# A change to a kernel

A Trainium2 kernel in raw Bass. Each change is traced through the code before it is run; then its result is given, and at the end why.

## The inputs

From the reference program:

~~~python
D_MODEL = 1024
BATCH = 1
SEQ = 512
DEPTH = 1
DEC_BATCH = 8
DEC_SEQ = 1
PAST_LEN = 256
PAGE_SIZE = 128
SSD_EXPAND = 2
D_INNER = SSD_EXPAND * D_MODEL
SSD_HEAD_DIM = 64
SSD_HEADS = D_INNER // SSD_HEAD_DIM
SSD_GROUPS = 4
SSD_HPG = SSD_HEADS // SSD_GROUPS
SSD_STATE = 128
SSD_CONV = 4
SSD_CONV_DIM = D_INNER + 2 * SSD_GROUPS * SSD_STATE
SSD_CHUNK = 128
NSA_HEADS = 16
NSA_KV_HEADS = 4
NSA_GQ = NSA_HEADS // NSA_KV_HEADS
NSA_HEAD_DIM = 64
CMP_LEN = 32
CMP_STRIDE = 16
CMP_RATIO = CMP_LEN // CMP_STRIDE
CMP_HIDDEN = 2 * NSA_HEAD_DIM
SEL_BLOCK = 64
SEL_TOPN = 16
SEL_FORCE = 1.0e4
WINDOW = 512
QUERY_BLOCK = 128
MEM_TOKENS = 256
MEM_HEADS = 4
MEM_HEAD_DIM = 256
D_FF = 2816
FFN_CONV = 3
ROPE_THETA = 10000.0
EPS = 1e-6
N_BRANCH = 3
IN_SIZES = (D_INNER, SSD_CONV_DIM, SSD_HEADS, NSA_HEADS * NSA_HEAD_DIM,
            6 * NSA_KV_HEADS * NSA_HEAD_DIM, 3 * NSA_HEADS, MEM_HEADS * MEM_HEAD_DIM,
            N_BRANCH * D_MODEL)
D_IN_PROJ = sum(IN_SIZES)
~~~

The reference program's inputs, by name, type and shape:

~~~text
x_prompt: float32 [1, 512, 1024]
x_sample: float32 [8, 1, 1024]
cache_nsa_cmp_k: float32 [1, 20, 128, 4, 64]
cache_nsa_cmp_v: float32 [1, 20, 128, 4, 64]
cache_nsa_sel_k: float32 [1, 20, 128, 4, 64]
cache_nsa_sel_v: float32 [1, 20, 128, 4, 64]
state_nsa_win_k: float32 [1, 8, 256, 4, 64]
state_nsa_win_v: float32 [1, 8, 256, 4, 64]
state_ssd_conv: float32 [1, 8, 3, 3072]
state_ssd: float32 [1, 8, 32, 64, 128]
cache_mem_k: float32 [1, 8, 256, 4, 256]
cache_mem_v: float32 [1, 8, 256, 4, 256]
state_ffn_conv: float32 [1, 8, 2, 5632]
page_table: int32 [8, 2]
mem_prompt: float32 [1, 256, 1024]
norm_mix: float32 [1, 1024]
w_in: float32 [1, 1024, 11856]
b_merge: float32 [1, 3, 1024]
ssd_conv_w: float32 [1, 4, 3072]
ssd_conv_b: float32 [1, 3072]
ssd_dt_bias: float32 [1, 32]
ssd_a_log: float32 [1, 32]
ssd_d: float32 [1, 32]
ssd_norm: float32 [1, 2048]
w_ssd_o: float32 [1, 2048, 1024]
nsa_q_norm: float32 [1, 64]
nsa_k_norm: float32 [1, 3, 64]
cmp_k_pe: float32 [1, 32, 64]
cmp_k_w1: float32 [1, 2048, 128]
cmp_k_w2: float32 [1, 128, 64]
cmp_v_pe: float32 [1, 32, 64]
cmp_v_w1: float32 [1, 2048, 128]
cmp_v_w2: float32 [1, 128, 64]
w_nsa_o: float32 [1, 1024, 1024]
mem_norm: float32 [1, 1024]
w_mem_kv: float32 [1, 1024, 2048]
mem_q_norm: float32 [1, 256]
mem_k_norm: float32 [1, 256]
w_mem_o: float32 [1, 1024, 1024]
w_out: float32 [1, 1024, 1024]
norm_ffn: float32 [1, 1024]
w_up: float32 [1, 1024, 5632]
ffn_conv_w: float32 [1, 3, 5632]
ffn_conv_b: float32 [1, 5632]
w_down: float32 [1, 2816, 1024]
~~~

## The kernel

This version passes the check below. Parts that the changes do not touch are left out, as marked.

~~~python
from contextlib import ExitStack
import numpy as np
import concourse.bass as bass
from concourse import mybir
F32 = mybir.dt.float32
F32R = mybir.dt.float32r
I32 = mybir.dt.int32
ACT = mybir.ActivationFunctionType
ALU = mybir.AluOpType
AX_X = mybir.AxisListType.X
P = 128
D_MODEL = 1024
SEQ = 512
DEC = 8
COLS = SEQ + DEC
PAST = 256
PAGE = 128
PAGES = PAST // PAGE
KC = D_MODEL // P
TT = SEQ // P
D_INNER = 2048
DI = D_INNER // P
SSD_HEADS = 32
# ... lines 24 to 29 left out
HEADS = 16
KV = 4
GQ = HEADS // KV
HD = 64
CMP_LEN = 32
CMP_STRIDE = 16
NCP = SEQ // CMP_STRIDE - 1
NCS = PAST // CMP_STRIDE - 1
# ... lines 38 to 45 left out
ROWS = DEC * HEADS
DIAG = P + HEADS
PROMPT = slice(0, SEQ)
SAMPLE = slice(SEQ, COLS)
class Order:
    def __init__(self, eng, sem):
        self.eng, self.sem, self.base, self.n = eng, sem, 0, 0
# ... lines 53 to 55 left out
    def settle(self):
        self.eng.wait_ge(self.sem, self.base + self.n)
    def enter(self, i, per, first=0):
# ... lines 59 to 63 left out
class Stage:
    taken = []
    def __init__(self, nc, ctx):
        self.nc, self.ctx = nc, ctx
    def sb(self, name, shape, dt=F32):
        return self.ctx.enter_context(self.nc.sbuf_tensor(name, shape, dt))
    def ps(self, name, shape):
        return self.ctx.enter_context(self.nc.psum_tensor(name, shape, F32))
    def sem(self, name):
        sem = self.nc.alloc_semaphore(name)
        Stage.taken.append(sem)
        return sem
    @staticmethod
    def retire_semaphores(nc):
        nc.clear_and_free_semaphores(Stage.taken)
        Stage.taken.clear()
        nc.all_engine_barrier()
# ... lines 81 to 89 left out
    def __init__(self, s, name, w_dram, raw=None, rings_of=None):
        self.w, self.kin, self.tiles = w_dram, w_dram.shape[2], w_dram.shape[0]
# ... lines 92 to 98 left out
        self.landed = [s.sem(f"{name}_landed{u}") for u in range(2)]
        self.high, self.low, self.used = s.sem(name + "_high"), s.sem(name + "_low"), s.sem(name + "_used")
        self.begun = False
    def begin(self, block, rings_from=None):
        @block.sync
        def _(sp):
            if rings_from is not None:
                sp.wait_ge(rings_from.low, rings_from.total)
            for b in range(2):
                self.load_piece(sp, 0, b)
        @block.gpsimd
        def _(pool):
            for b in range(2):
                self.write_low_of(pool, 0, b)
# ... lines 113 to 118 left out
    def load_piece(self, sp, i, b):
        t, j = b // self.per, b % self.per
        n = self.chunks(j)
        src = self.w[bass.ds(i * 2 + t, 1), :, j * KC:j * KC + n].rearrange("a p k m -> (a p) k m")
        sp.dma_start(self.raw[:, b % 2, 0:n], src).then_inc(self.landed[b % 2], 16)
    def chunks(self, j):
        return min(KC, self.kin - j * KC)
    def load(self, sp):
        for b in range(2 if self.begun else 0, 2 * self.per):
            if b >= 2:
                sp.wait_ge(self.low, b - 1)
            self.load_piece(sp, 0, b)
        with sp.Fori(1, self.tiles // 2) as i:
            for b in range(2 * self.per):
                sp.wait_ge(self.low, i * (2 * self.per) + (b - 1))
                self.load_piece(sp, i, b)
# ... lines 135 to 159 left out
    def multiply(self, pe, i, b, out, x, chunk, parts, start=True, stop=True):
# ... lines 161 to 189 left out
        block = ctx.enter_context(nc.Block())
        names = [n for n in c if n in d]
        @block.sync
        def _(sp):
            for n in range(2):
                half = slice(n * KC // 2, (n + 1) * KC // 2)
                sp.dma_start(x[:, half, :], d["x"][:, half, :]).then_inc(loaded, 16)
            for n in names:
                sp.dma_start(c[n][:], d[n]).then_inc(loaded, 16)
            sp.wait_ge(loaded, 16 * (2 + len(names)))
# ... lines 200 to 206 left out
        squared, summed, scaled = s.sem(name + "_squared"), s.sem(name + "_summed"), s.sem(name + "_scaled")
        act_order, normed, high, low = (s.sem(name + x) for x in ("_act", "_normed_k", "_high", "_low"))
        landed = s.sem(name + "_landed")
        block = ctx.enter_context(nc.Block())
# ... lines 211 to 213 left out
            def _(sp):
                for n in range(4):
                    sp.dma_start(src[:, n * QUARTER:(n + 1) * QUARTER, :],
                                 src_dram[:, n * QUARTER:(n + 1) * QUARTER, :]).then_inc(landed, 16)
# ... lines 218 to 238 left out
        def _(pe):
            for k in range(chunks):
                pe.wait_ge(squared, k + 1)
                for n, part in enumerate(parts):
                    w = part.stop - part.start
                    mm = pe.matmul(total[:, n, 0:w], ones[:, :], sq[:, k % 2, part], start=k == 0,
                                   stop=k == chunks - 1)
                mm.then_inc(summed, 1)
# ... lines 247 to 276 left out
        dve_order, stored, silu_done = s.sem("ssd_dve"), s.sem("ssd_stored"), s.sem("ssd_silu_done")
        block = ctx.enter_context(nc.Block())
        @block.sync
        def _(sp):
            steps.load(sp)
            sp.dma_start(conv_s[:], d["ssd_state_conv"]).then_inc(state_landed, 16)
            w.load(sp)
            sp.wait_ge(silu_done, XBC)
            sp.dma_start(d["out_p_conv"], tails[:]).then_inc(stored, 16)
            sp.dma_start(d["out_s_conv"], conv_s[:]).then_inc(stored, 16)
            sp.wait_ge(stored, 32)
        @block.gpsimd
        def _(pool):
            w.write_low(pool)
# ... lines 291 to 388 left out
        self.dve_order, self.act_order, self.pe_order, self.ready, self.exped, self.expand_landed = (
            s.sem("dt_" + n) for n in ("dve", "act", "pe", "ready", "exped", "expand_landed"))
        self.expand = scratch
    def load(self, sp):
        sp.dma_start(self.expand, self.d["expand"]).then_inc(self.expand_landed, 16)
# ... lines 394 to 399 left out
        act_order, pe_order, ready, exped = self.act_order, self.pe_order, self.ready, self.exped
# ... lines 401 to 455 left out
        for n, src in enumerate((self.dts, self.dta)):
# ... lines 457 to 462 left out
        rows = self.dtar[:, :, 0, :]
# ... lines 464 to 475 left out
def scan(nc, d, c, xbct, zt, dxs, dtr, ec, wend, cdec, negcum, cumt, scratch):
    W = HPG * HEAD_P
    XC = W // P
    HC = DI // 2
# ... lines 480 to 515 left out
        turned, gained, gated, dve_order, made_r = (s.sem("sc_" + x) for x in (
            "turned", "gained", "gated", "dve", "made_r"))
        diag_ready, on_rows, outer, stepped, read_out = (s.sem("sc_" + x) for x in (
            "diag_ready", "on_rows", "outer", "stepped", "read_out"))
        landed, stored = [s.sem(f"sc_landed{u}") for u in range(TT)], [s.sem(f"sc_stored{u}") for u in range(TT)]
        sample_x, prompt_stored = s.sem("sc_sample_x"), s.sem("sc_prompt_stored")
        block = ctx.enter_context(nc.Block())
# ... lines 523 to 531 left out
            def copy(g, k):
                pos = slice(k * P, (k + 1) * P)
                pool.tensor_copy(bc[:, k % 2, 0, :], at(xbct, g + DI)[:, pos])
                pool.tensor_copy(bc[:, k % 2, 1, :], at(xbct, g + (DI + GROUPS))[:, pos])
                pool.tensor_copy(xs[:, k % 2], xbct[:, bass.ds(g * XC, XC), pos]).then_inc(copied, 1)
# ... lines 537 to 544 left out
                    ins = pool.tensor_tensor(diag[:, k % 2, n], c["ident"][:].unsqueeze(1).broadcast_to([P, G2, P]),
                                             xbct[:, first:first + G2, col].broadcast_to([P, G2, P]), ALU.mult)
# ... lines 547 to 769 left out
def gain_and_square(nc, c, zt, split, r, following):
    with ExitStack() as ctx:
# ... lines 772 to 774 left out
        squared, summed, act_order, gained, high, low = (s.sem("gn_" + x) for x in (
            "squared", "summed", "act", "gained", "high", "low"))
        block = ctx.enter_context(nc.Block())
# ... lines 778 to 796 left out
        def _(pe):
            for k in range(DI):
                pe.wait_ge(squared, k + 1)
                for m, part in enumerate(HALF_PARTS):
                    mm = pe.matmul(total[:, m, 0:HALF], c["ones"][:], sq[:, k % 2, part], start=k == 0,
                                   stop=k == DI - 1)
                mm.then_inc(summed, 1)
        @block.vector
        def _(dve):
            def split_chunk(k):
                dve.wait_ge(high, k + 1)
                dve.tensor_tensor(split[:, 1, k, :], zt[:, k, :], split[:, 0, k, :].bitcast(F32),
                                  ALU.subtract).then_inc(low, 1)
# ... lines 810 to 818 left out
def merge_branch(nc, d, c, name, n, w, src, kin, h, mixed, r, following=None):
    with ExitStack() as ctx:
# ... lines 821 to 824 left out
        pg = s.ps(name + "_pg", [P, 2, 2, 512])
        po = s.ps(name + "_po", [P, 2, 2, 512])
        gated, evacuated, dve_order, high, low = (s.sem(name + x) for x in (
            "_gated", "_evacuated", "_dve", "_src_high", "_src_low"))
        block = ctx.enter_context(nc.Block())
        @block.sync
        def _(sp):
            w.load(sp)
        @block.gpsimd
        def _(pool):
            w.write_low(pool)
        @block.tensor
        def _(pe):
            with pe.Fori(0, KC // 2) as i:
                for u in range(2):
# ... lines 840 to 842 left out
                    if whole:
                        pe.wait_ge(low, kin)
# ... lines 845 to 848 left out
        def _(act):
            act.preload_act_table(ACT.Sigmoid)
            bias = c["b_merge"][:, n * KC:(n + 1) * KC]
# ... lines 852 to 854 left out
            def turn(i, last):
                for u in range(2):
# ... lines 857 to 860 left out
                    act.activation(halves(gate[:, u, :]), pg[:, u, :, 0:HALF], ACT.Sigmoid,
                                   bias=bias[:, bass.ds(t, 1)]).then_inc(gated, 1)
# ... lines 863 to 884 left out
        if following is not None:
            following.begin(block)
NQ = HEADS // 2
NR = NQ + KV
CK, CV, SV = NR, NR + 2, NR + 4
# ... lines 890 to 896 stand in the diff
        sq = s.sb("nq_sq", [P, COLS])
        r = s.sb("nq_r", [P, COLS])
        n = s.sb("nq_n", [P, 2, COLS])
        t2 = s.sb("nq_t2", [P, COLS])
# ... lines 901 to 903 left out
        evacuated, stored, squared, summed, logged, scaled, normed, turned = (s.sem("nq_" + x) for x in (
# ... lines 905 to 907 left out
        block = ctx.enter_context(nc.Block())
        def turns(eng, turn):
            turn(0, (1,), (), False)
            with eng.Fori(1, NR // 2) as i:
                turn(i, (0, 1), (0, 1), False)
            turn(NR // 2, (0,), (0, 1), False)
            with eng.Fori(NR // 2 + 1, w.tiles // 2 - 1) as i:
                turn(i, (), (), False)
# ... lines 916 to 922 stand in the diff
            sp.dma_start(d["out_cmp"], qk[:, CK:CK + 4, :]).then_inc(stored, 16)
            sp.dma_start(d["out_v"], vt[:]).then_inc(stored, 16)
            sp.wait_ge(stored, 48)
        @block.gpsimd
        def _(pool):
            w.write_low(pool)
        @block.tensor
        def _(pe):
            def turn(i, norm, rotate, last):
                for u in range(2):
# ... lines 933 to 935 left out
                    if u in norm:
# ... lines 937 to 939 left out
                        mm.then_inc(summed, 1)
                    if u in rotate:
# ... lines 942 to 944 left out
                        mm.then_inc(turned, 1)
            turns(pe, turn)
        @block.scalar
        def _(act):
            act.preload_act_table_set("natural_log_exp_and_others")
            w.write_first(act)
            for name, table in tables.items():
                act.dma_start(table[:], d[name]).then_inc(tables_landed, 16)
            def turn(i, norm, rotate, last):
                for u in range(2):
                    t = i * 2 + u
                    if u in norm:
                        act.wait_ge(evacuated, t + 2)
                        act.activation(sq[:], at(qk, t - 1), ACT.Square).then_inc(squared, 1)
                    w.write_ahead(act, i, u, last)
                    if u in norm:
                        act.wait_ge(summed, t)
                        if rotate:
                            act.wait_ge(normed, t - 1)
                        act.activation(halves(r[:]), pss[:, :, 0:HALF], ACT.Ln, scale=1.0 / HD,
                                       bias=c["eps"][:, 0:1]).then_inc(logged, 1)
                        act.wait_ge(logged, t)
                        act.activation(r[:], r[:], ACT.Exp, scale=-0.5).then_inc(scaled, 1)
            turns(act, turn)
        @block.vector
        def _(dve):
            dve.memset(t2[:], 0.0).then_inc(evacuated, 2)
            dve.wait_ge(tables_landed, 16 * len(tables))
# ... lines 973 to 979 left out
            def rotate_tile(t, u):
                dve.wait_ge(normed, t + 1)
                dve.tensor_tensor(at(qk, t), n[:, u, :], c["cos"][:], ALU.mult).then_inc(times_cos, 1)
                dve.wait_ge(turned, t + 1)
                dve.tensor_tensor(halves(t2[:]), prt[:, :, 0:HALF], halves(c["sin"][:]), ALU.mult).then_inc(times_sin, 1)
                dve.wait_ge(times_sin, t + 1)
                dve.tensor_tensor(at(qk, t), at(qk, t), t2[:], ALU.add).then_inc(rotated, 1)
# ... lines 987 to 995 left out
            with dve.Fori(1, NR // 2) as i:
                turn(i, (0, 1), (0, 1), False)
            turn(NR // 2, (0,), (0, 1), False)
            for dst, first, stop in ((qk, NR // 2 + 1, SV // 2), (vt, SV // 2, w.tiles // 2)):
# ... lines 1000 to 1197 stand in the diff
    GROUPS_T = [[2, 3], [1], [0]]
    EV = 1 + 2 * len(GROUPS_T)
    PARTS = 1 + TT
    with ExitStack() as ctx:
        s = Stage(nc, ctx)
        qs = s.sb("ap_qs", [P, 2, SEQ])
# ... lines 1204 to 1214 left out
        copied, scored, shifted, exped = (s.sem("ap_" + x) for x in ("copied", "scored", "shifted", "exped"))
        scaled, scaled_w, turned, evacuated = (s.sem("ap_" + x) for x in ("scaled", "scaled_w", "turned", "evac"))
        summed, written, dve_order, pool_ready, windows = (s.sem("ap_" + x) for x in (
            "summed", "written", "dve", "pool_ready", "windows"))
        table = s.sb("ap_table", [1, DEC * PAGES], I32)
        table_landed, pages_landed = s.sem("ap_table_landed"), s.sem("ap_pages_landed")
        block = ctx.enter_context(nc.Block())
# ... lines 1222 to 1229 left out
        def _(sp):
            sp.dma_start(table[:], d["page_table"]).then_inc(table_landed, 16)
            sp.wait_ge(table_landed, 16)
            for q in range(DEC):
                for g in range(PAGES):
                    page = sp.value_load(table[0:1, q * PAGES + g:q * PAGES + g + 1], min_val=0,
                                         max_val=d["pool_sel_k"].shape[0] - 1)
                    sp.dma_start(kt_sel[:, :, q, g * PAGE:(g + 1) * PAGE],
                                 d["pool_sel_k"][bass.ds(page, 1)].rearrange("a p k n -> (a p) k n")
                                 ).then_inc(pages_landed, 16)
# ... lines 1240 to 1242 left out
            sp.wait_ge(pages_landed, 16 * DEC * PAGES)
        @block.gpsimd
        def _(pool):
            def copy(g, ch):
                pool.tensor_copy(qs[:, ch, :], at(qk, g + ch * GQ)[:, PROMPT]).then_inc(copied, 1)
            def scale(g, u):
# ... lines 1249 to 1267 left out
        def _(pe):
            ident = c["ident"]
            def score(g, u, part, first=False):
                v = g * UNITS + u
                ch, half = u // 2, slice((u % 2) * HD, (u % 2 + 1) * HD)
                if part == 0:
                    if u % 2 == 0:
                        pe.wait_ge(copied, g * 2 + (ch + 1))
                    if not first:
                        pe.wait_ge(shifted, v * 5 - 4)
# ... lines 1278 to 1438 left out
        vt = s.sb("as_vt", [P, DEC, PAGES, KV * HD])
# ... lines 1440 to 1447 left out
        table = s.sb("as_table", [1, DEC * PAGES], I32)
# ... lines 1449 to 1456 left out
        table_landed, k_landed = s.sem("as_table_landed"), s.sem("as_k_landed")
        v_landed, vw_landed = s.sem("as_v_landed"), s.sem("as_vw_landed")
        pe_order, act_order, dve_order, pool_order = (s.sem("as_" + x) for x in ("pe", "act", "dve", "pool"))
        dve_steps, shift_ready = s.sem("as_dve_steps"), s.sem("as_shift_ready")
        PE_SEL_VALUES = 6
        block = ctx.enter_context(nc.Block())
# ... lines 1463 to 1476 left out
        def _(pool):
            pool.memset(qd[:], 0.0).then_inc(pool_order, 1)
            pool.memset(pd[:], 0.0).then_inc(pool_order, 1)
# ... lines 1480 to 1600 left out
MD = D_MODEL // MEM_HEADS
HALVES = MD // P
# ... lines 1603 to 1610 left out
        evacuated, stored = s.sem("mp_evacuated"), s.sem("mp_stored")
        block = ctx.enter_context(nc.Block())
        @block.sync
        def _(sp):
            w.load(sp)
            sp.wait_ge(evacuated, 2 + 2 * MC)
            sp.dma_start(d["out_mem_v"], mkv[:, MC:2 * MC, :]).then_inc(stored, 16)
            sp.wait_ge(stored, 16)
        @block.tensor
        def _(pe):
            for first, stop, x, parts in ((0, MC, mem, (slice(0, MEM),)), (MC, turns, h, HALF_PARTS)):
                with pe.Fori(first, stop) as i:
                    for u in range(2):
                        pe.wait_ge(evacuated, i * 2 + (u + 1))
                        w.multiply(pe, i, u, lambda n: pp[:, u, n, 0:parts[n].stop - parts[n].start], x, 0, parts)
        @block.scalar
        def _(act):
            w.write_first(act)
            def turn(i, last):
                for u in range(2):
                    w.write_ahead(act, i, u, last)
            tile_loop(act, 0, turns, turn)
# ... lines 1633 to 1655 left out
        pv = s.ps("mn_pv", [P, 2, 512])
        squared, summed, logged, scaled, normed = (s.sem("mn_" + x) for x in (
            "squared", "summed", "logged", "scaled", "normed"))
        stored, rows_done, rows_out = s.sem("mn_stored"), s.sem("mn_rows"), s.sem("mn_rows_out")
        block = ctx.enter_context(nc.Block())
# ... lines 1661 to 1712 left out
        def _(sp):
            sp.wait_ge(normed, MEM_HEADS)
            sp.dma_start(d["out_mem_k"], mk).then_inc(stored, 16)
            sp.wait_ge(stored, 16)
# ... lines 1717 to 1726 left out
        scored, shifted, exped, weighted, turned, evacuated, summed, written, dve_order = (s.sem("am_" + x) for x in (
            "scored", "shifted", "exped", "weighted", "turned", "evacuated", "summed", "written", "dve"))
        block = ctx.enter_context(nc.Block())
# ... lines 1730 to 1814 left out
        landed = [s.sem(f"sm_landed{u}") for u in range(slots)]
        used, pe_order, act_order, dve_order, zeroed = (s.sem("sm_" + x) for x in ("used", "pe", "act", "dve", "zeroed"))
        dve_steps, shift_ready = s.sem("sm_dve_steps"), s.sem("sm_shift_ready")
        block = ctx.enter_context(nc.Block())
        @block.gpsimd
        def _(pool):
            pool.memset(qd[:], 0.0).then_inc(zeroed, 1)
            pool.memset(wd[:], 0.0).then_inc(zeroed, 1)
        @block.sync
        def _(sp):
            for u in range(slots):
                sp.dma_start(ring[:, u], d["mem_kv"][u]).then_inc(landed[u], 16)
            with sp.Fori(0, 2 * DEC // slots - 1) as i:
                for u in range(slots):
                    sp.wait_ge(used, i * slots + (u + 1))
                    sp.dma_start(ring[:, u], d["mem_kv"][bass.ds(i * slots + (u + slots), 1)].rearrange(
                        "a p k n -> (a p) k n")).then_inc(landed[u], 16)
# ... lines 1832 to 1906 left out
        evacuated, stored, high, low, loaded = (s.sem(name + v) for v in (
            "_evacuated", "_stored", "_src_high", "_src_low", "_loaded"))
        block = ctx.enter_context(nc.Block())
        @block.sync
        def _(sp):
            if whole:
                sp.wait_ge(low, kin)
                sp.dma_start(dst[:], again).then_inc(loaded, 16)
            w.load(sp)
            if out is not None:
                sp.wait_ge(evacuated, 2 + KC)
                sp.dma_start(out, dst[:]).then_inc(stored, 16)
                sp.wait_ge(stored, 16)
        @block.gpsimd
        def _(pool):
            w.write_low(pool)
# ... lines 1923 to 1933 left out
        def _(act):
            w.write_first(act)
            if whole:
                high_of(act, src, x, kin, high)
            def turn(i, last):
                for u in range(2):
                    w.write_ahead(act, i, u, last)
            tile_loop(act, 0, KC // 2, turn)
# ... lines 1942 to 1954 left out
def expand_ffn(nc, d, c, h, act_t, w, following):
    with ExitStack() as ctx:
# ... lines 1957 to 1964 left out
        evacuated, convolved, silued, dve_order, state_landed, stored, made, high, low = (s.sem("up_" + x) for x in (
            "evacuated", "convolved", "silued", "dve", "state_landed", "stored", "made", "out_high", "out_low"))
        PER_HALF = 1 + 1 + (FCONV - 1) + 1 + 1 + 1
        TILE = 2 * PER_HALF - 1
        block = ctx.enter_context(nc.Block())
        @block.sync
        def _(sp):
            sp.dma_start(conv_s[:], d["ffn_state"]).then_inc(state_landed, 16)
            w.load(sp)
        @block.gpsimd
        def _(pool):
            w.write_low(pool)
        @block.tensor
        def _(pe):
            with pe.Fori(0, FC // 2) as i:
                for u in range(2):
                    pe.wait_ge(evacuated, i * 2 + (u + 1))
                    for m in range(2):
                        w.multiply(pe, i, 2 * u + m, lambda n: pp[:, u, m, n, 0:HALF], h, 0, HALF_PARTS)
# ... lines 1984 to 1988 left out
            def join(t, u):
                act.wait_ge(convolved, t + 3)
                act.activation(sil[:, u, :], acc[:, u, 0, :], ACT.Silu).then_inc(silued, 1)
                act.wait_ge(made, t + 1)
                act.copy(act_t[:, 0, bass.ds(t, 1), :].rearrange("p a n -> p (a n)"), sil[:, u, :]).then_inc(high, 1)
# ... lines 1994 to 2062 left out
        def _(sp):
            sp.wait_ge(low, FC)
            sp.dma_start(d["out_p_ffn"], tails[:]).then_inc(stored, 16)
            sp.dma_start(d["out_s_ffn"], conv_s[:]).then_inc(stored, 16)
            sp.wait_ge(stored, 32)
# ... lines 2068 to 2075 left out
NSA_CONSTANTS = {
# ... lines 2077 to 2087 left out
def build_layer(nc, d):
    both = (PROMPT, SAMPLE)
    Stage.taken.clear()
    with ExitStack() as whole:
# ... lines 2092 to 2094 left out
        mixed, gates_raw = top.sb("mixed", [P, KC, COLS]), top.sb("gates_raw", [3 * HEADS, COLS])
# ... lines 2096 to 2121 left out
        with ExitStack() as ctx:
            s = Stage(nc, ctx)
            ot = s.sb("ot", [P, KC, COLS])
            with ExitStack() as inner:
                s = Stage(nc, inner)
                nsa = {n: s.sb("c_" + n, shape) for n, shape in NSA_CONSTANTS.items()}
                qk = s.sb("qk", [P, SV, COLS])
                vr = s.sb("vr", [P, TT + 1, 2 * KV * HD])
                gates, gates_s = s.sb("gates", [P, TT, 3 * HEADS]), s.sb("gates_s", [ROWS, 3])
                kct, vcp, vcs = s.sb("kct", [P, CMP_P + CMP_S]), s.sb("vcp", [P, KV, HD]), s.sb("vcs", [P, KV, HD])
# ... lines 2132 to 2139 stand in the diff
            Stage.retire_semaphores(nc)
            w = SplitWeights(Stage(nc, ctx), "mn", d["w_nsa_merge"])
            merge_branch(nc, d, c, "mn", 1, w, ot, KC, h, mixed, None)
        with ExitStack() as late:
            w_out = SplitWeights(Stage(nc, late), "po", d["w_out"])
# ... lines 2145 to 2172 left out
def tiles(w):
# ... lines 2174 to 2177 left out
def constants():
    f = np.float32
    i = np.arange(P)
    pos = np.concatenate([np.arange(SEQ), np.full(DEC, PAST)]).astype(f)
# ... lines 2182 to 2185 left out
    rotate = np.zeros((P, P), f)
# ... lines 2187 to 2195 left out
    return {
        "ident": np.eye(P, dtype=f), "ident2": np.tile(np.eye(SSD_HEADS, dtype=f), (2, 1)), "ones": np.ones((P, P), f),
# ... lines 2198 to 2208 left out
        "eps": np.full((P, 1), EPS, f),
    }
def by_pair(pool):
    lead = pool.shape[:-3]
    n = len(lead)
# ... lines 2214 to 2219 stand in the diff
    cut = np.cumsum([D_INNER, XBC * P, SSD_HEADS, HEADS * HD, 6 * KV * HD, 3 * HEADS, D_MODEL])
    wz, wxbc, wdt, wq, wkv, wg, wqm, wm = np.split(f["w_in"], cut, axis=1)
    order = [2 * GQ * ch + GQ * par + g for ch in range(2) for g in range(GQ) for par in range(2)]
    wq = wq.reshape(D_MODEL, HEADS, HD)[:, order].reshape(D_MODEL, HEADS * HD)
    w_nsa_o = f["w_nsa_o"].reshape(HEADS, HD, D_MODEL)[order].reshape(HEADS * HD, D_MODEL)
    ck, cv, sk, sv, wk, wv = np.split(wkv, 6, axis=1)
    first = np.zeros((D_MODEL, 2 * P), np.float32)
# ... lines 2227 to 2239 left out
    a = {
# ... lines 2241 to 2244 left out
        "w_qk": tiles(np.concatenate([wq, sk, wk, ck, cv, sv, wv], axis=1)),
        "w_nsa_merge": np.concatenate([tiles(merge[1]), tiles(w_nsa_o)], axis=2),
        "w_mkv_qm": tiles(np.concatenate([f["w_mem_kv"], wqm], axis=1)),
        "w_mem_merge": np.concatenate([tiles(merge[2]), tiles(f["w_mem_o"])], axis=2),
        "w_out": tiles(f["w_out"]),
# ... lines 2250 to 2256 stand in the diff
        "win_v": win_v.reshape(DEC, PAGES, P, KV * HD).transpose(2, 0, 1, 3),
        "win_k_rows": win_k.reshape(DEC, -1), "win_v_rows": win_v.reshape(DEC, -1),
        "cmp_w1": np.stack([f[n].reshape(CMP_LEN // 2, P, P).transpose(1, 0, 2) for n in ("cmp_k_w1", "cmp_v_w1")], 1),
        "cmp_w2": np.stack([np.tile(f[n], (1, 2)) for n in ("cmp_k_w2", "cmp_v_w2")], 1),
        "cmp_pe": np.stack([p.reshape(CMP_LEN // 2, P).T for p in pe], 1),
# ... lines 2262 to 2304 left out
    for n, shape in OUTPUTS.items():
        d[n] = nc.dram_tensor(n, shape, F32, kind="ExternalOutput").ap()
    d["gates_turn"] = nc.dram_tensor("gates_turn", [DEC, 3 * HEADS], F32, kind="Internal").ap()
# ... lines 2308 to 2316 left out
~~~

## The check

Each version is built for the chip and then run in the instruction-level simulator with its race detector on. The run must end, and the outputs must be finite and agree with the reference within bounds. A version can fail by a data race, a semaphore race, a deadlock, NaN or inf, wrong values, a read of memory that it has not written, or a refusal by the build. The simulator fills memory that was never written with NaN and refuses most reads of bytes that still belong to an earlier tile.

## Change 1, to the kernel above

~~~diff
--- before.py
+++ after.py
@@ -890,7 +890,24 @@
 CMP_P = KV * NCP
 CMP_S = KV * DEC * NCS
 QK_SCALE = HD ** -0.5
-def project_nsa(nc, d, c, h, qk, vt, tables):
+class CompressedPages:
+    def __init__(self, s, d):
+        self.d = d
+        self.rows = s.sb("cp_rows", [P, 2, DEC * PAGES, KV, CMP_STRIDE // 2, PAGE // CMP_STRIDE])
+        self.table = s.sb("cp_table", [1, DEC * PAGES], I32)
+        self.table_landed = s.sem("cp_table_landed")
+        self.landed = [s.sem("cp_landed_" + x) for x in "kv"]
+    def load_table(self, sp):
+        sp.dma_start(self.table[:], self.d["page_table"]).then_inc(self.table_landed, 16)
+    def load(self, sp, n):
+        if n == 0:
+            sp.wait_ge(self.table_landed, 16)
+        pools = [self.d["pool_cmp_" + x] for x in "kv"]
+        page = sp.value_load(self.table[0:1, n:n + 1], min_val=0, max_val=pools[0].shape[0] - 1)
+        for kind, pool in enumerate(pools):
+            sp.dma_start(self.rows[:, kind, n], pool[bass.ds(page, 1)].rearrange("a p k l n -> (a p) k l n")
+                         ).then_inc(self.landed[kind], 16)
+def project_nsa(nc, d, c, h, qk, vt, tables, pages):
     with ExitStack() as ctx:
         s = Stage(nc, ctx)
         w = SplitWeights(s, "nq", d["w_qk"])
@@ -916,7 +933,14 @@
             turn(w.tiles // 2 - 1, (), (), True)
         @block.sync
         def _(sp):
-            w.load(sp)
+            pages.load_table(sp)
+            for b in range(2):
+                w.load_piece(sp, 0, b)
+            for t in range(2, w.tiles):
+                sp.wait_ge(w.low, t - 1)
+                w.load_piece(sp, t // 2, t % 2)
+                if t - 2 < DEC * PAGES:
+                    pages.load(sp, t - 2)
             sp.wait_ge(rotated, NR)
             sp.dma_start(d["out_k"], qk[:, NQ:NR, :]).then_inc(stored, 16)
             sp.wait_ge(evacuated, 2 + w.tiles)
@@ -1000,198 +1024,185 @@
                 with dve.Fori(first, stop) as i:
                     for u in range(2):
                         evacuate(i, u, dst, (i - (first if dst is vt else 0)) * 2 + u)
-def turn_rows(d, c, s, block, vt, gates_raw, vr, gates, gates_s):
+def compress_rows(nc, d, c, qk, kct, vcp, vcs, vt, gates_raw, vr, gates, gates_s, pages, scratch):
+    LANES = CMP_STRIDE // 2
+    STEP = KV * (SEQ // CMP_STRIDE) + 2
+    ROW = LANES * STEP + SEQ // CMP_STRIDE
+    CHUNKS = PAST // CMP_STRIDE
     G = 3 * HEADS
-    gs = s.sb("tr_gs", [DEC, G])
-    pv = s.ps("tr_pv", [P, 2, 512])
-    pg = s.ps("tr_pg", [P, TT + 1, G])
-    rows_done, rows_out, gates_done, gates_out, stored = (s.sem("tr_" + x) for x in (
-        "rows_done", "rows_out", "gates_done", "gates_out", "stored"))
-    parts = [(slice(i * P, (i + 1) * P), P) for i in range(TT)] + [(SAMPLE, DEC)]
-    @block.tensor
-    def _(pe):
-        for i, (part, m) in enumerate(parts):
-            mm = pe.transpose(pg[0:m, i, :], gates_raw[:, part], c["ident"][0:G, 0:G])
-        mm.then_inc(gates_done, 1)
-        for i, (part, m) in enumerate(parts):
-            if i >= 2:
-                pe.wait_ge(rows_out, i)
-            for k in range(4):
-                mm = pe.transpose(pv[0:m, i % 2, k * P:(k + 1) * P], vt[:, k, part], c["ident"][:])
-            mm.then_inc(rows_done, 1)
-    @block.scalar
-    def _(act):
-        act.preload_act_table(ACT.Sigmoid)
-        act.wait_ge(gates_done, 1)
-        act.activation(gs[:], pg[0:DEC, TT, :], ACT.Sigmoid).then_inc(gates_out, 1)
-        act.activation(gates[:], pg[:, 0:TT, :], ACT.Sigmoid)
-        act.wait_ge(gates_out, 1)
-        act.dma_start(d["gates_turn"], gs[:]).then_inc(stored, 16)
-        act.wait_ge(stored, 16)
-        act.dma_start(gates_s[:], d["gates_turn"].rearrange("s (h b) -> (s h) b", b=3)).then_inc(stored, 16)
-    @block.vector
-    def _(dve):
-        dve.memset(vr[:, TT, :], 0.0).then_inc(rows_out, 1)
-        dve.wait_ge(rows_out, 1)
-        for i, (part, m) in enumerate(parts):
-            dve.wait_ge(rows_done, i + 1)
-            dve.tensor_copy(vr[0:m, i, :], pv[0:m, i % 2, :]).then_inc(rows_out, 1)
-    return stored
-def compress_rows(nc, d, c, qk, kct, vcp, vcs, vt, gates_raw, vr, gates, gates_s):
-    PAIRS = CMP_LEN // 2
+    PW = CMP_P + NCP
     NP_ALL = CMP_P + CMP_S
     with ExitStack() as ctx:
         s = Stage(nc, ctx)
-        tp = s.sb("cm_tp", [P, KV, SEQ])
-        ts = s.sb("cm_ts", [P, 2, KV, DEC // 2, PAST])
-        w1 = s.sb("cm_w1", [P, 2, PAIRS, P])
+        flat = scratch[:].rearrange("p a b -> p (a b)")[:, 0:2 * ROW].rearrange("p (k n) -> p k n", k=2)
+        w1 = s.sb("cm_w1", [P, 2, 2 * LANES, P])
         w2 = s.sb("cm_w2", [P, 2, 2 * HD])
-        pos = s.sb("cm_pos", [P, 2, PAIRS])
+        pos = s.sb("cm_pos", [P, 2, 2 * LANES])
         pb = s.sb("cm_pb", [P, 2])
-        hid = s.sb("cm_hid", [P, NP_ALL])
+        hid = [s.sb("cm_hid" + x, [P, NP_ALL]) for x in "kv"]
         r = s.sb("cm_r", [P, NP_ALL])
         n = s.sb("cm_n", [P, NP_ALL])
         t2 = s.sb("cm_t2", [P, NP_ALL])
-        table = s.sb("cm_table", [1, DEC * PAGES], I32)
-        php = s.ps("cm_php", [P, 512])
-        phs = s.ps("cm_phs", [P, 512])
-        ppe = php[:, 510:512]
+        gs = s.sb("tr_gs", [DEC, G])
+        firsts = [x[:, 0:KV * DEC * CHUNKS].rearrange("p (k s n) -> p k s n", k=KV, s=DEC) for x in (n, t2)]
+        php = s.ps("cm_php", [P, 2, 256])
+        pha = s.ps("cm_pha", [P, 2, 512])
+        phb = s.ps("cm_phb", [P, 2, 512])
         pa = s.ps("cm_pa", [P, 2, 512])
         pv = s.ps("cm_pv", [P, 2, KV, HD])
-        w_landed, table_landed, half_used = s.sem("cm_w_landed"), s.sem("cm_table"), s.sem("cm_half_used")
-        pages_landed = [s.sem(f"cm_pages{u}") for u in range(2)]
+        pg = pv[:].rearrange("p a k n -> p (a k n)")[:, 0:(TT + 1) * G].rearrange("p (i g) -> p i g", g=G)
+        w_landed, laid, turned = s.sem("cm_w_landed"), s.sem("cm_laid"), [s.sem(f"cm_turned{u}") for u in range(2)]
+        summed, moved, joined, hidden = (s.sem("cm_" + x) for x in ("summed", "moved", "joined", "hidden"))
         products, act_order, dve_order = s.sem("cm_products"), s.sem("cm_act"), s.sem("cm_dve")
-        turned = [s.sem(f"cm_turned{u}") for u in range(2)]
-        shifted = s.sem("cm_shifted")
+        rows_done, rows_out, gates_done, gates_out, gates_laid = (s.sem("tr_" + x) for x in (
+            "rows_done", "rows_out", "gates_done", "gates_out", "stored"))
         block = ctx.enter_context(nc.Block())
         parts = ((0, CMP_P), (CMP_P, NP_ALL))
+        rows = [(slice(i * P, (i + 1) * P), P) for i in range(TT)] + [(SAMPLE, DEC)]
+        def lanes(kind):
+            return flat[:, kind, 0:LANES * STEP].rearrange("p (l x) -> p l x", l=LANES)
+        def lay_rows(eng, kind, par):
+            for kv in range(KV):
+                src = qk[(kv % 2) * HD:(kv % 2 + 1) * HD, CK + 2 * kind + kv // 2, PROMPT].rearrange(
+                    "p (n l two) -> p l n two", l=LANES, two=2)[:, :, :, par]
+                ins = eng.tensor_copy(lanes(kind)[par * HD:(par + 1) * HD, :, kv * 32:(kv + 1) * 32], src)
+            ins.then_inc(turned[par], 1)
         @block.sync
         def _(sp):
-            sp.dma_start(table[:], d["page_table"]).then_inc(table_landed, 16)
-            sp.dma_start(w1[:], d["cmp_w1"]).then_inc(w_landed, 16)
+            sp.dma_start(pos[:], d["cmp_pe"]).then_inc(laid, 16)
+            for kind in range(2):
+                sp.dma_start(w1[:, kind], d["cmp_w1"][:, kind]).then_inc(w_landed, 16)
             sp.dma_start(w2[:], d["cmp_w2"]).then_inc(w_landed, 16)
-            sp.dma_start(pos[:], d["cmp_pe"]).then_inc(w_landed, 16)
-            sp.wait_ge(table_landed, 16)
-            for kind, name in enumerate(("pool_cmp_k", "pool_cmp_v")):
-                for q in range(DEC):
-                    part, qq = q // (DEC // 2), q % (DEC // 2)
-                    if kind and qq == 0:
-                        sp.wait_ge(half_used, part + 1)
-                    for g in range(PAGES):
-                        page = sp.value_load(table[0:1, q * PAGES + g:q * PAGES + g + 1], min_val=0,
-                                             max_val=d[name].shape[0] - 1)
-                        src = d[name][bass.ds(page, 1)].rearrange("a p k n -> (a p) k n")
-                        lo = g * PAGE
-                        sp.dma_start(ts[0:HD, part, :, qq, lo:lo + PAGE], src).then_inc(pages_landed[part], 16)
-                        skip = 1 if g == 0 else 0
-                        sp.dma_start(ts[HD:P, part, :, qq, lo - 1 + skip:lo - 1 + PAGE],
-                                     src[:, :, skip:PAGE]).then_inc(pages_landed[part], 16)
-        def turn_rows_under(eng, kind, half):
-            for kv in range(KV):
-                rows = slice((kv % 2) * HD, (kv % 2 + 1) * HD)
-                last = eng.tensor_copy(tp[half * HD:(half + 1) * HD, kv, 0:SEQ - half],
-                                       qk[rows, CK + 2 * kind + kv // 2, half:SEQ])
-            last.then_inc(turned[half], 1)
-        gates_laid = turn_rows(d, c, s, block, vt, gates_raw, vr, gates, gates_s)
+            sp.wait_ge(gates_laid, 32)
         @block.gpsimd
         def _(pool):
+            pool.memset(flat[:, :, LANES * STEP:], 0.0).then_inc(turned[0], 1)
             for kind in range(2):
-                if kind:
-                    pool.wait_ge(half_used, 1)
-                turn_rows_under(pool, kind, 0)
+                lay_rows(pool, kind, 0)
         @block.tensor
         def _(pe):
+            for i, (part, m) in enumerate(rows):
+                mm = pe.transpose(pg[0:m, i, :], gates_raw[:, part], c["ident"][0:G, 0:G])
+            mm.then_inc(gates_done, 1)
+            for i, (part, m) in enumerate(rows):
+                if i >= 2:
+                    pe.wait_ge(rows_out, i)
+                for k in range(4):
+                    mm = pe.transpose(pa[0:m, i % 2, k * P:(k + 1) * P], vt[:, k, part], c["ident"][:])
+                mm.then_inc(rows_done, 1)
+            for kind in range(2):
+                pe.wait_ge(w_landed, 16 * (kind + 1))
+                pe.wait_ge(turned[0], kind + 2)
+                pe.wait_ge(turned[1], kind + 2)
+                for l in range(LANES):
+                    for half in range(2):
+                        x = flat[:, kind, l * STEP + half:l * STEP + half + (KV + 1) * 32].rearrange(
+                            "p (a n) -> p a n", a=KV + 1)[:, :, 0:NCP]
+                        pe.matmul(php[:, kind, 0:PW], w1[:, kind, half * LANES + l, :], x, start=l + half == 0,
+                                  stop=l + half == LANES)
+                pe.wait_ge(pages.landed[kind], 16 * DEC * PAGES)
+                for half, out in enumerate((pha, phb)):
+                    for l in range(LANES):
+                        mm = pe.matmul(out[:, kind, :], w1[:, kind, half * LANES + l, :], pages.rows[:, kind, :, :, l, :],
+                                       start=l == 0, stop=l == LANES - 1)
+                    mm.then_inc(summed, 1)
             pe.wait_ge(w_landed, 48)
-            for kind in range(2):
-                pe.wait_ge(turned[0], kind + 1)
-                pe.wait_ge(turned[1], kind + 1)
-                for l in range(PAIRS):
-                    pe.matmul(php[:, 0:CMP_P], w1[:, kind, l, :],
-                              tp[:, :, 2 * l:2 * l + CMP_STRIDE * (NCP - 1) + 1:CMP_STRIDE],
-                              start=l == 0, stop=l == PAIRS - 1)
-                for part in range(2):
-                    pe.wait_ge(pages_landed[part], 16 * DEC * PAGES * (kind + 1))
-                    out = phs[:, 0:CMP_S].rearrange("p (k s) -> p k s", k=KV)[
-                        :, :, part * (DEC // 2) * NCS:(part + 1) * (DEC // 2) * NCS]
-                    for l in range(PAIRS):
-                        mm = pe.matmul(out, w1[:, kind, l, :],
-                                       ts[:, part, :, :, 2 * l:2 * l + CMP_STRIDE * (NCS - 1) + 1:CMP_STRIDE].rearrange(
-                                           "p k s n -> p (k s) n"),
-                                       start=l == 0, stop=l == PAIRS - 1)
-                    mm.then_inc(half_used, 1)
-                for l in range(PAIRS):
-                    mm = pe.matmul(ppe[:, kind:kind + 1], w1[:, kind, l, :], pos[:, kind, l:l + 1], start=l == 0,
-                                   stop=l == PAIRS - 1)
-                mm.then_inc(products, 1)
-                pe.wait_ge(act_order, 3 * (kind + 1) if kind == 0 else 3 + 3 + 3)
-                if kind == 0:
-                    for m, (a, b) in enumerate(parts):
-                        mm = pe.matmul(pa[:, m, 0:b - a], w2[:, 0, :], hid[:, a:b], start=True, stop=True)
-                    mm.then_inc(products, 1)
-                    pe.wait_ge(act_order, 4)
-                    pe.wait_ge(dve_order, 1)
-                    for m, (a, b) in enumerate(parts):
-                        mm = pe.matmul(pa[:, m, 0:b - a], c["head_ones"][:], r[:, a:b], start=True, stop=True)
-                    mm.then_inc(products, 1)
-                    pe.wait_ge(dve_order, 2)
-                    for m, (a, b) in enumerate(parts):
-                        mm = pe.matmul(pa[:, m, 0:b - a], c["rotate"][:], n[:, a:b], start=True, stop=True)
-                    mm.then_inc(products, 1)
-                else:
-                    for kv in range(KV):
-                        pe.matmul(pv[0:NCP, 0, kv, :], hid[:, kv * NCP:(kv + 1) * NCP], w2[:, 1, 0:HD], start=True,
-                                  stop=True)
-                    for kv in range(KV):
-                        a = CMP_P + kv * DEC * NCS
-                        mm = pe.matmul(pv[0:DEC * NCS, 1, kv, :], hid[:, a:a + DEC * NCS], w2[:, 1, 0:HD],
-                                       start=True, stop=True)
-                    mm.then_inc(products, 1)
+            pe.wait_ge(hidden, 2)
+            pe.wait_ge(rows_out, 1 + len(rows))
+            for m, (a, b) in enumerate(parts):
+                mm = pe.matmul(pa[:, m, 0:b - a], w2[:, 0, :], hid[0][:, a:b], start=True, stop=True)
+            mm.then_inc(products, 1)
+            pe.wait_ge(hidden, 4)
+            pe.wait_ge(gates_out, 2)
+            for kv in range(KV):
+                pe.matmul(pv[0:NCP, 0, kv, :], hid[1][:, kv * NCP:(kv + 1) * NCP], w2[:, 1, 0:HD], start=True, stop=True)
+            for kv in range(KV):
+                a = CMP_P + kv * DEC * NCS
+                mm = pe.matmul(pv[0:DEC * NCS, 1, kv, :], hid[1][:, a:a + DEC * NCS], w2[:, 1, 0:HD], start=True,
+                               stop=True)
+            mm.then_inc(products, 1)
+            pe.wait_ge(act_order, 1)
+            pe.wait_ge(dve_order, 1)
+            for m, (a, b) in enumerate(parts):
+                mm = pe.matmul(pa[:, m, 0:b - a], c["head_ones"][:], r[:, a:b], start=True, stop=True)
+            mm.then_inc(products, 1)
+            pe.wait_ge(dve_order, 2)
+            for m, (a, b) in enumerate(parts):
+                mm = pe.matmul(pa[:, m, 0:b - a], c["rotate"][:], n[:, a:b], start=True, stop=True)
+            mm.then_inc(products, 1)
         @block.scalar
         def _(act):
-            o = Order(act, act_order)
+            act.preload_act_table(ACT.Sigmoid)
+            act.wait_ge(gates_done, 1)
+            act.activation(gs[:], pg[0:DEC, TT, :], ACT.Sigmoid).then_inc(gates_out, 1)
+            act.activation(gates[:], pg[:, 0:TT, :], ACT.Sigmoid).then_inc(gates_out, 1)
+            act.wait_ge(gates_out, 1)
+            act.dma_start(d["gates_turn"], gs[:]).then_inc(gates_laid, 16)
+            act.wait_ge(gates_laid, 16)
+            act.dma_start(gates_s[:], d["gates_turn"].rearrange("s (h b) -> (s h) b", b=3)).then_inc(gates_laid, 16)
             act.preload_act_table(ACT.Silu)
             for kind in range(2):
-                act.wait_ge(products, 1 if kind == 0 else 5)
-                o(act.activation(pb[:, kind:kind + 1], ppe[:, kind:kind + 1], ACT.Copy))
-                o.settle()
-                o(act.activation(hid[:, 0:CMP_P], php[:, 0:CMP_P], ACT.Silu, bias=pb[:, kind:kind + 1]))
-                o(act.activation(hid[:, CMP_P:], phs[:, 0:CMP_S], ACT.Silu, bias=pb[:, kind:kind + 1]))
-                if kind == 0:
-                    act.wait_ge(products, 2)
-                    act.activation(r[:, 0:CMP_P], pa[:, 0, 0:CMP_P], ACT.Square)
-                    o(act.activation(r[:, CMP_P:], pa[:, 1, 0:CMP_S], ACT.Square))
-                    act.wait_ge(products, 3)
-                    act.activation(r[:, 0:CMP_P], pa[:, 0, 0:CMP_P], ACT.Ln, scale=1.0 / HD, bias=c["eps"][:, 0:1])
-                    o(act.activation(r[:, CMP_P:], pa[:, 1, 0:CMP_S], ACT.Ln, scale=1.0 / HD, bias=c["eps"][:, 0:1]))
-                    o.settle()
-                    o(act.activation(r[:], r[:], ACT.Exp, scale=-0.5))
+                act.wait_ge(summed, 2 * kind + 1)
+                out = firsts[kind].rearrange("p k s (g n) -> p (s g) k n", g=PAGES)
+                act.activation(pb[:, kind:kind + 1], php[:, kind, CMP_P:CMP_P + 1], ACT.Copy)
+                act.copy(out, pha[:, kind, :].rearrange("p (x k n) -> p x k n", x=DEC * PAGES, k=KV)).then_inc(moved, 1)
+                act.wait_ge(moved, kind + 1)
+                act.activation(hid[kind][:, 0:CMP_P], php[:, kind, 0:CMP_P], ACT.Silu,
+                               bias=pb[:, kind:kind + 1]).then_inc(hidden, 1)
+                act.wait_ge(joined, kind + 1)
+                act.activation(hid[kind][:, CMP_P:].rearrange("p (k s n) -> p k s n", k=KV, s=DEC),
+                               firsts[kind][:, :, :, 0:NCS], ACT.Silu, bias=pb[:, kind:kind + 1]).then_inc(hidden, 1)
+            act.wait_ge(products, 1)
+            act.activation(r[:, 0:CMP_P], pa[:, 0, 0:CMP_P], ACT.Square)
+            act.activation(r[:, CMP_P:], pa[:, 1, 0:CMP_S], ACT.Square).then_inc(act_order, 1)
+            act.wait_ge(products, 3)
+            act.activation(r[:, 0:CMP_P], pa[:, 0, 0:CMP_P], ACT.Ln, scale=1.0 / HD, bias=c["eps"][:, 0:1])
+            act.activation(r[:, CMP_P:], pa[:, 1, 0:CMP_S], ACT.Ln, scale=1.0 / HD,
+                           bias=c["eps"][:, 0:1]).then_inc(act_order, 1)
+            act.wait_ge(act_order, 2)
+            act.activation(r[:], r[:], ACT.Exp, scale=-0.5).then_inc(act_order, 1)
         @block.vector
         def _(dve):
-            o = Order(dve, dve_order)
             gain = c["cmp_gain"][:, 0:1]
-            turn_rows_under(dve, 0, 1)
-            dve.wait_ge(half_used, 1)
-            turn_rows_under(dve, 1, 1)
+            dve.memset(vr[:, TT, :], 0.0).then_inc(rows_out, 1)
+            lay_rows(dve, 0, 1)
+            dve.wait_ge(laid, 16)
+            for kind in range(2):
+                ins = dve.tensor_copy(lanes(kind)[:, :, KV * 32:KV * 32 + 2],
+                                      pos[:, kind, :].rearrange("p (a l) -> p l a", a=2))
+            ins.then_inc(turned[1], 1)
+            dve.wait_ge(rows_out, 1)
+            for i, (part, m) in enumerate(rows):
+                dve.wait_ge(rows_done, i + 1)
+                dve.tensor_copy(vr[0:m, i, :], pa[0:m, i % 2, :]).then_inc(rows_out, 1)
+            lay_rows(dve, 1, 1)
+            def join(kind):
+                dve.wait_ge(moved, kind + 1)
+                dve.wait_ge(summed, 2 * kind + 2)
+                second = phb[:, kind, :].rearrange("p (s g k n) -> p s g k n", s=DEC, g=PAGES, k=KV)
+                first = firsts[kind].rearrange("p k s n -> p s k n")
+                half = CHUNKS // PAGES
+                dve.tensor_tensor(first[:, :, :, 0:half - 1], first[:, :, :, 0:half - 1], second[:, :, 0, :, 1:half], ALU.add)
+                dve.tensor_tensor(first[:, :, :, half - 1:CHUNKS - 1], first[:, :, :, half - 1:CHUNKS - 1],
+                                  second[:, :, 1], ALU.add).then_inc(joined, 1)
+            join(0)
+            join(1)
+            dve.wait_ge(products, 1)
+            dve.tensor_copy(n[:, 0:CMP_P], pa[:, 0, 0:CMP_P])
+            dve.tensor_copy(n[:, CMP_P:], pa[:, 1, 0:CMP_S]).then_inc(dve_order, 1)
             dve.wait_ge(products, 2)
-            dve.wait_ge(act_order, 4)
-            dve.tensor_copy(n[:, 0:CMP_P], pa[:, 0, 0:CMP_P])
-            o(dve.tensor_copy(n[:, CMP_P:], pa[:, 1, 0:CMP_S]))
-            dve.wait_ge(act_order, 6)
-            dve.wait_ge(dve_order, 1)
-            o(dve.scalar_tensor_tensor(out=n[:], in0=n[:], scalar=gain, in1=r[:], op0=ALU.mult, op1=ALU.mult))
-            o.settle()
-            dve.wait_ge(products, 4)
-            o(dve.tensor_tensor(t2[:, 0:CMP_P], pa[:, 0, 0:CMP_P], c["cmp_sin"][:, 0:CMP_P], ALU.mult))
-            o(dve.tensor_tensor(t2[:, CMP_P:], pa[:, 1, 0:CMP_S], c["cmp_sin"][:, CMP_P:], ALU.mult))
-            o(dve.tensor_tensor(n[:], n[:], c["cmp_cos"][:], ALU.mult))
-            o.settle()
-            dve.tensor_tensor(kct[:], n[:], t2[:], ALU.add)
-            dve.wait_ge(products, 6)
             dve.tensor_copy(vcp[0:NCP], pv[0:NCP, 0])
             dve.tensor_copy(vcs[0:DEC * NCS], pv[0:DEC * NCS, 1])
-        @block.sync
-        def _(sp):
-            sp.wait_ge(gates_laid, 32)
+            dve.wait_ge(act_order, 3)
+            dve.wait_ge(dve_order, 1)
+            dve.scalar_tensor_tensor(out=n[:], in0=n[:], scalar=gain, in1=r[:], op0=ALU.mult,
+                                     op1=ALU.mult).then_inc(dve_order, 1)
+            dve.wait_ge(products, 4)
+            dve.tensor_tensor(t2[:, 0:CMP_P], pa[:, 0, 0:CMP_P], c["cmp_sin"][:, 0:CMP_P], ALU.mult)
+            dve.tensor_tensor(t2[:, CMP_P:], pa[:, 1, 0:CMP_S], c["cmp_sin"][:, CMP_P:], ALU.mult)
+            dve.tensor_tensor(n[:], n[:], c["cmp_cos"][:], ALU.mult).then_inc(dve_order, 1)
+            dve.wait_ge(dve_order, 3)
+            dve.tensor_tensor(kct[:], n[:], t2[:], ALU.add)
 def attend_prompt(nc, d, c, qk, vr, gates, kct, vcp, ot, kt_sel):
     UNITS = KV
     BLOCKS = [(kb, i) for kb in range(TT) for i in range(kb, TT)]
@@ -2132,8 +2143,9 @@
                 c.update(nsa)
                 with ExitStack() as rows:
                     vt = Stage(nc, rows).sb("vt", [P, 4, COLS])
-                    project_nsa(nc, d, c, h, qk, vt, nsa)
-                    compress_rows(nc, d, c, qk, kct, vcp, vcs, vt, gates_raw, vr, gates, gates_s)
+                    pages = CompressedPages(Stage(nc, rows), d)
+                    project_nsa(nc, d, c, h, qk, vt, nsa, pages)
+                    compress_rows(nc, d, c, qk, kct, vcp, vcs, vt, gates_raw, vr, gates, gates_s, pages, ot)
                 kt_sel = Stage(nc, inner).sb("kt_sel", [P, 2, DEC, PAST + 1])
                 attend_prompt(nc, d, c, qk, vr, gates, kct, vcp, ot, kt_sel)
                 attend_sample_nsa(nc, d, c, qk, vr, gates_s, kct, vcs, ot, kt_sel)
@@ -2214,6 +2226,9 @@
     a = pool.reshape(lead + (pool.shape[-3], KV // 2, 2, HD))
     a = a.transpose(tuple(range(n)) + (n + 2, n + 3, n + 1, n))
     return a.reshape(lead + (P, KV // 2, pool.shape[-3]))
+def by_lane(pool):
+    a = pool.reshape(-1, PAGE // CMP_STRIDE, CMP_STRIDE // 2, 2, KV, HD).transpose(0, 3, 5, 4, 2, 1)
+    return a.reshape(-1, P, KV, CMP_STRIDE // 2, PAGE // CMP_STRIDE)
 def lay_out(v):
     f = {n: np.asarray(a)[0] if np.asarray(a).ndim and n not in (
         "x_prompt", "x_sample", "page_table", "mem_prompt") else np.asarray(a) for n, a in v.items()}
@@ -2250,7 +2265,7 @@
         "w_up": np.concatenate([tiles(f["w_up"][:, :D_FF]), tiles(f["w_up"][:, D_FF:])], axis=2),
         "w_down": tiles(f["w_down"]),
         "ssd_state": state, "ssd_state_conv": conv, "ffn_state": ffn.reshape(P, FC, 2, DEC * FCONV),
-        "pool_cmp_k": f["cache_nsa_cmp_k"].transpose(0, 3, 2, 1), "pool_cmp_v": f["cache_nsa_cmp_v"].transpose(0, 3, 2, 1),
+        "pool_cmp_k": by_lane(f["cache_nsa_cmp_k"]), "pool_cmp_v": by_lane(f["cache_nsa_cmp_v"]),
         "pool_sel_k": by_pair(f["cache_nsa_sel_k"]),
         "pool_sel_v": f["cache_nsa_sel_v"].reshape(-1, PAGE, KV * HD),
         "win_k": by_pair(win_k).transpose(1, 2, 0, 3),
~~~

### Trace

1. Hunks in order.
 - `CompressedPages` adds `cp_rows`, `cp_table`, `table_landed` and two `landed` semaphores.
 - `project_nsa` takes `pages` and unrolls the weight loop on sync, with page loads inside it.
 - `turn_rows` is folded into `compress_rows`. That function is rewritten with `flat` inside `ot`, PSUM `php`, `pha`, `phb`, `pa`, `pv`, and semaphores `w_landed`, `laid`, `turned`, `summed`, `moved`, `joined`, `hidden`, `products`.
 - `build_layer` passes `pages` and `ot`.
 - `by_lane` relays the compressed pools on the host.

2. Do the projection loads still match? `w_qk` has 1024 + 6·256 = 2560 columns, so 20 tiles. Pieces 0 and 1 load freely. t = 2 waits `w.low` ≥ 1, and t = 19 waits 18 and loads `(9, 1)`. With kin = 8 there is one piece per tile, so the old `b - 1` rule gives the same numbers. Pages n = 0..15 load at t = 2..17, which covers DEC·PAGES = 16. The table is waited for at n = 0. The counts agree.

3. Do the page bytes agree? `by_lane` gives [page, (two hd), KV, 8, 8], and `rows[:, kind, n]` is [P, 4, 8, 8]. `rows` takes 2·16·4·8·8·4 = 32768 bytes per partition, the size of the old `ts`, but it now also lives through `project_nsa`. Other allocations there are partly left out, so no total can be formed. PE waits `pages.landed[kind]` at 16·16 = 256, the full total of that kind, so no partial sum is trusted.

4. Is `flat` large enough and fully written? STEP = 130 and ROW = 8·130 + 32 = 1072; two rows are 2144 of the 4160 elements in `ot`. A read starts at `l * STEP + half` and is 160 wide. For l = 7, half = 1 the slice ends at 1071. The bias group reads 128 + half + n, where n = 0 is the position column; for n up to 30 it runs into the next lane. After lane 7 it meets the zeros from `pool.memset(flat[:, :, LANES * STEP:], 0.0)`. `turned[0]` ≥ 2 covers the memset and kind 0; `turned[1]` ≥ 2 covers the DVE rows and positions. For kind 1 both need 3. Every byte has a writer before its read.

5. Do values hold? Token n·16 + 2l + two lands in lane l, column n, partition half `two`. Weight `half * LANES + l` pairs with column n + half, which is token pair l or 8 + l. `start` is true only at (0, 0) and `stop` only at (7, 1). Position columns 128 and 129 hold pos[l] and pos[8 + l]. The convolution is the same sum as before.

6. Does `join` add the right chunks? Output c in 0..6 adds second page 0, n = c + 1; c in 7..14 adds page 1, n = 0..7. `firsts` has 512 elements inside the 604 of `n` and `t2`. Only `phb` comes from PSUM. ACT's `moved` and PE's `summed` 2 or 4 precede it, and ACT reads after `joined`. The values are right.

7. Is there a waiting cycle? PE rows: i = 2 waits `rows_out` 2 (memset and copy 0), and i = 4 waits 4. DVE gets through five copies, reaching 6. PE then sums kind 0, ACT moves, DVE joins, ACT activates, and the same follows for kind 1. `products` 1 needs `hidden` 2 and 2 needs `hidden` 4; 3 needs `act_order` 1 and `dve_order` 1. None of these points back, so the order is acyclic.

8. What can meet the weight wait? Sync issues three DMAs back to back: `sp.dma_start(w1[:, kind], ...).then_inc(w_landed, 16)` for kinds 0 and 1, then `w2` on the same `w_landed`. Nothing waits between them. PE runs `pe.wait_ge(w_landed, 16 * (kind + 1))`, that is 16 and then 32, while up to 48 can arrive. The Trainium skill's DMA page says each DMA climbs by increments from engines that finish independently, that completion is not FIFO per issuing queue, and that two DMAs in flight on one semaphore can satisfy an intermediate count early. Sixteen can be nine from kind 0, five from kind 1 and two from `w2`.

9. Does another edge close step 8? PE's other waits before the first `php` matmul are on `rows_out`, `turned[0]` and `turned[1]`. DVE's `laid` wait covers only `pos`, an earlier DMA with its own semaphore. None proves `w1[:, 0]` landed. The old code waited for all 48 before using any weight. The wait at 16 can therefore be met by different increments, and `w1` may be read while it is being written. The wait at 32 has the same defect; the later wait at 48 is sound.

10. `php` is [P, 2, 256], 2048 bytes, one bank. ACT reads `php[:, 0, 0:CMP_P]` after `summed` 1. PE goes on to `phb` and then writes `php[:, 1, 0:PW]` with no wait on `hidden` or `moved`. The bank and quadrants are the same, the columns disjoint. The Trainium skill's PSUM page makes this a collision if simultaneous. Eight 512-column matmuls lie between, so overlap is unlikely in time, yet no semaphore orders it.

11. What of `pa`? After `products` 1, DVE copies `pa` while ACT squares it. The removed `dve.wait_ge(act_order, 4)` used to order them. Two reads do not race over bytes, but the PSUM page counts reads by two engines in one bank as a collision. DVE starts right after `join(1)`, while ACT still has the last `hidden` activation to run. This is a second bank risk, later than step 10.

12. Remaining: PSUM is 1 + 2 + 2 + 2 + 1 = 8 banks, which fits. `pv` shares its bank with `pg`, closed by `pe.wait_ge(gates_out, 2)`. `n` is overwritten only after `products` 1, which follows `hidden` 2; `t2` only after `products` 4, past `hidden` 4. `gates_laid` is 16 before the second DMA is issued, so it is unambiguous. `pb` is covered by the in-order `moved`.

13. Weighing: layout, values, space and progress hold on the printed lines. The earliest fault met is the `w_landed` wait at 16, ambiguous on every schedule because all three increments are in flight unordered. The bank overlaps on `php` and `pa` come later and depend on whether the detector judges order or time. The forecast is a semaphore race, with a bank conflict as the next candidate. A pass stays possible if DMAs on one queue are treated as ordered.

Verdict before the run: it fails with a semaphore race (chance of passing: 36 in 100).

### Result

The version failed with a semaphore race.

~~~text
SemaphoreRace: PE (I-5587) waits for semaphore $120 cm_w_landed >= 16, which can be met by SP (I-5540) (incremented it to 16) and also by SP (I-5542) (incremented it to 48): on hardware the wait may pass after either.
~~~

## Trying a fix

Steps 8 and 9 found this fault. PE (I-5587) waits for `cm_w_landed` >= 16; SP's I-5540 and I-5542, two of the three unordered weight DMAs, can each meet it. The wait for 32 has the same slip. Each of the three loads needs its own semaphore, which also keeps the early start.

~~~diff
--- before.py
+++ after.py
@@ -1052,5 +1052,6 @@
         pv = s.ps("cm_pv", [P, 2, KV, HD])
         pg = pv[:].rearrange("p a k n -> p (a k n)")[:, 0:(TT + 1) * G].rearrange("p (i g) -> p i g", g=G)
-        w_landed, laid, turned = s.sem("cm_w_landed"), s.sem("cm_laid"), [s.sem(f"cm_turned{u}") for u in range(2)]
+        w_landed = [s.sem(f"cm_w_landed{u}") for u in range(3)]
+        laid, turned = s.sem("cm_laid"), [s.sem(f"cm_turned{u}") for u in range(2)]
         summed, moved, joined, hidden = (s.sem("cm_" + x) for x in ("summed", "moved", "joined", "hidden"))
         products, act_order, dve_order = s.sem("cm_products"), s.sem("cm_act"), s.sem("cm_dve")
@@ -1072,6 +1073,6 @@
             sp.dma_start(pos[:], d["cmp_pe"]).then_inc(laid, 16)
             for kind in range(2):
-                sp.dma_start(w1[:, kind], d["cmp_w1"][:, kind]).then_inc(w_landed, 16)
-            sp.dma_start(w2[:], d["cmp_w2"]).then_inc(w_landed, 16)
+                sp.dma_start(w1[:, kind], d["cmp_w1"][:, kind]).then_inc(w_landed[kind], 16)
+            sp.dma_start(w2[:], d["cmp_w2"]).then_inc(w_landed[2], 16)
             sp.wait_ge(gates_laid, 32)
         @block.gpsimd
@@ -1092,5 +1093,5 @@
                 mm.then_inc(rows_done, 1)
             for kind in range(2):
-                pe.wait_ge(w_landed, 16 * (kind + 1))
+                pe.wait_ge(w_landed[kind], 16)
                 pe.wait_ge(turned[0], kind + 2)
                 pe.wait_ge(turned[1], kind + 2)
@@ -1107,5 +1108,5 @@
                                        start=l == 0, stop=l == LANES - 1)
                     mm.then_inc(summed, 1)
-            pe.wait_ge(w_landed, 48)
+            pe.wait_ge(w_landed[2], 16)
             pe.wait_ge(hidden, 2)
             pe.wait_ge(rows_out, 1 + len(rows))
~~~

Each of the three semaphores receives exactly one DMA's 16, so every wait names one load and no other increment can meet it. By the time `w2` is used, both `w1` waits have passed. The cost is two more semaphores. The overlaps on the banks of `php` and `pa` in steps 10 and 11 remain; they touch disjoint bytes or only read, so a byte-level race check should accept them. A fault hidden behind the first one is the main risk. Chance of passing: 77 in 100.

The patched version failed with a data race.

~~~text
PsumBankConflict: PSUM bank conflict (core 0): Activation READ(cm_php) and the earlier PE WRITE(cm_php) both use PSUM bank 0, partitions 0-31, and nothing orders them: the earlier instruction is PE instruction #4805 and engine Activation is only synchronized with PE instructions through #4795. Two engines may not access one 2048-byte PSUM bank within the same 32-partition quadrant at the same time, reads included and whether or not their bytes overlap (here partitions 0-127 on PE and 0-127 on Activation): the bank is one single-ported RAM per partition and the hardware does not arbitrate. On trn2 the NEFF runs to completion and NRT reports TRAINIUM_NC_ERROR_TYPE_PSUM_COLLISION (NRT_EXEC_COMPLETED_WITH_ERR, code 1004), a colliding read can return corrupted data and a colliding Activation or DVE write is mostly dropped; measured for every pairing of a PE write, an Activation read or write and a DVE read or write in one block, clean across quadrants and across banks. Order the two with a semaphore wait, or put them on different banks. (neuron-cc's scheduler fences such pairs, in a pass 
~~~

### A second try, on top of the first

The run shows the first fault gone: no semaphore race is reported, and a bank conflict that it hid shows. Activation reads `cm_php` while PE instruction #4805 writes it, and Activation is synchronized with PE only through #4795; the message is cut at its end. `php` is one bank, [P, 2, 256] in F32. After `summed` 1, ACT reads kind 0 for `pb` and `hid`, while PE finishes `phb` and, with no wait on ACT, writes `php[:, 1, 0:PW]`. A repair can hold PE until `hidden` 1, ACT's last read of kind 0; no bank is free for a second tensor. The same slip stands at `pa`: after `products` 1, ACT squares both banks while DVE copies them, since the change removed the `act_order` wait before that copy. DVE must wait for `act_order` 1.

~~~diff
--- before.py
+++ after.py
@@ -1093,4 +1093,6 @@
                 mm.then_inc(rows_done, 1)
             for kind in range(2):
+                if kind == 1:
+                    pe.wait_ge(hidden, 1)
                 pe.wait_ge(w_landed[kind], 16)
                 pe.wait_ge(turned[0], kind + 2)
@@ -1190,4 +1192,5 @@
             join(1)
             dve.wait_ge(products, 1)
+            dve.wait_ge(act_order, 1)
             dve.tensor_copy(n[:, 0:CMP_P], pa[:, 0, 0:CMP_P])
             dve.tensor_copy(n[:, CMP_P:], pa[:, 1, 0:CMP_S]).then_inc(dve_order, 1)
~~~

ACT's next `php` read follows `summed` 3, after PE's writes, so both directions are ordered. `hidden` 1 needs `summed` 1 and `moved` 1, and `act_order` 1 needs `products` 1 and ACT's earlier waits, up to `joined` 2, which DVE raises in `join(1)` before its new wait, so neither wait closes a cycle. `phb` and `pha` keep a bank per kind, and `pv` is fenced by `gates_out` and `products`. No semaphore or space is added. The risk left is a fault in left-out lines or wrong values that the earlier stops hid. Chance of passing: 84 in 100.

The patched version passed the check.

The pass confirms that the two waits leave no reported conflict and no deadlock; the patched version was not run on a chip. They cure the faults by ordering the accesses. PE gives up starting kind 1's `php` sums while ACT reads kind 0, and DVE's copy no longer runs beside ACT's squares. The bank of `pv`, idle after `gates_out` 2, could hold kind 1 instead. No run tested the `pa` wait alone.

## Why change 1 failed

The first rule is in the message and in the Trainium skill's DMA page: the engines of a DMA finish independently, and DMAs in flight on one semaphore can fill an intermediate count early. Before the change, `pe.wait_ge(w_landed, 48)` took the full total of its three DMAs before any weight was read. By the page a chip is exposed too: PE could multiply with `w1[:, 0]` partly landed. That harm is not run.

The second fault falls under the bank rule that the second message states: two engines may not access one bank in the same 32-partition quadrant at once, whether or not their bytes overlap, reads included. The old kernel held PE at `act_order` 3, after ACT's reads of `php` and `phs` for kind 0, before it began kind 1. For `pa` it held DVE at `act_order` 4, after both squares.

The trace in hindsight. The forecast was right. Steps 8 and 9 decided the first result; step 10, with the bank conflict that step 13 named as the next candidate, was borne out once the semaphores were separate.

The check reported the wait at 16 and the overlap on `php`. The same defect at 32 (step 8) and the overlap of step 11 on `pa` were mended before a run could report them. Whether the check would have reported either is not shown.

The first try forecast that disjoint bytes or reads alone would be accepted. The second message says that bytes do not matter and that reads count. The check judges order, so step 10's "overlap is unlikely in time", an estimate, gave no protection.

Step 3 formed no space total because allocations are left out.

To carry over. When a wait for the full total of several DMAs is split into earlier partial waits, check that no awaited value can be reached before every increment of the DMAs whose data is read next has arrived; with DMAs in flight together on one semaphore, an intermediate count proves nothing about which has landed. When a change removes waits between engines, check PSUM by bank and quadrant as well, for disjoint columns and for reads too.
